# A change to a kernel

A Trainium2 kernel in Tile. Each change is traced through the code before it is run; then its result is given, and at the end why.

## The inputs

From the reference program:

~~~python
D_MODEL = 1024
BATCH = 1
SEQ = 1024
DEPTH = 1
DEC_BATCH = 1
DEC_SEQ = 1024
PAST_LEN = 128
HEAD_DIM = 64
A_HEADS = 8
A_KV = 2
B_HEADS = 8
B_KV = 2
A_WIDTH = A_HEADS * HEAD_DIM
B_WIDTH = B_HEADS * HEAD_DIM
WINDOW = 128
BLOCK = 128
N_META = 16
GRID_W = 64
ROPE_THETA = 10000.0
LN_EPS = 1e-5
RMS_EPS = 1e-6
NEG_INF = -1e30
ALPHA = (2.0 * DEPTH) ** 0.25
BETA = (8.0 * DEPTH) ** -0.25
IN_SPLITS = (A_HEADS * HEAD_DIM, A_KV * HEAD_DIM, A_KV * HEAD_DIM, A_WIDTH,
             B_HEADS * HEAD_DIM, B_KV * HEAD_DIM, B_KV * HEAD_DIM, B_WIDTH,
             D_MODEL, D_MODEL)
D_IN = sum(IN_SPLITS)
kernel_name = "hybrid_window_axial_gqa_encoder"
_drawn_inputs = setup_inputs
def setup_inputs(seed: int = 0) -> dict:
    key = jax.random.key(seed)
    ks = jax.random.split(key, 13)
    f32 = jnp.float32
    return {
        "x_prompt": jax.random.normal(ks[0], (BATCH, SEQ, D_MODEL), f32),
        "x_sample": jax.random.normal(ks[1], (DEC_BATCH, DEC_SEQ, D_MODEL), f32),
        "meta_tokens": jax.random.normal(ks[2], (N_META, D_MODEL), f32),
        "w_in": jax.random.normal(ks[3], (DEPTH, D_MODEL, D_IN), f32) * D_MODEL ** -0.5,
        "attn_a_sink": jax.random.normal(ks[4], (DEPTH, A_HEADS), f32) * 0.5,
        "q_norm_b": 1.0 + 0.02 * jax.random.normal(ks[5], (DEPTH, HEAD_DIM), f32),
        "k_norm_b": 1.0 + 0.02 * jax.random.normal(ks[6], (DEPTH, HEAD_DIM), f32),
        "w_branch_a": jax.random.normal(ks[7], (DEPTH, A_WIDTH, D_MODEL), f32) * (A_WIDTH ** -0.5 * BETA),
        "w_branch_b": jax.random.normal(ks[8], (DEPTH, B_WIDTH, D_MODEL), f32) * (B_WIDTH ** -0.5 * BETA),
        "w_out": jax.random.normal(ks[9], (DEPTH, D_MODEL, D_MODEL), f32) * (D_MODEL ** -0.5 * BETA),
        "ln_gain": 1.0 + 0.02 * jax.random.normal(ks[10], (DEPTH, D_MODEL), f32),
        "ln_bias": 0.02 * jax.random.normal(ks[11], (DEPTH, D_MODEL), f32),
    }
def setup_inputs(seed=0):
    import zlib
    import numpy as np
    out = dict(_drawn_inputs(seed))
    spreads = {}
    factors = {'meta_tokens': 8.0,
     'w_in': 4.794,
     'attn_a_sink': 8.0,
     'q_norm_b': 8.0,
     'k_norm_b': 8.0,
     'w_branch_a': 5.43,
     'w_branch_b': 8.0,
     'w_out': 4.8,
     'ln_gain': 2.919,
     'ln_bias': 2.83}
    for name, (base, spread) in spreads.items():
        noise = np.random.default_rng([zlib.crc32(name.encode()), seed]).standard_normal(out[name].shape)
        drawn = base * np.exp(spread * noise) if base else spread * noise
        out[name] = __import__('jax').numpy.asarray(drawn.astype(out[name].dtype))
    for name, factor in factors.items():
        out[name] = (out[name] * factor).astype(out[name].dtype)
    return out
~~~

## The kernel

This version passes the check below.

~~~python
from contextlib import ExitStack
import heapq
import math
import re
from types import SimpleNamespace
import numpy as np
import concourse.bass as bass
from concourse import mybir
from concourse._compat import with_exitstack
F32 = mybir.dt.float32
F32R = mybir.dt.float32r
BF16 = mybir.dt.bfloat16
I32 = mybir.dt.int32
AF = mybir.ActivationFunctionType
ALU = mybir.AluOpType
AX = mybir.AxisListType
PSUM = bass.MemoryType.PSUM
DRAM = bass.MemoryType.DRAM
P = 128
D = 1024
S = 1024
NT = S // P
KT = D // P
HD = 64
NH = 8
NKV = 2
G = 4
NM = 16
XF = 3
WF1 = 8
GSPLIT = 1
DELAY = {
    "pe": {"pe": 0.0, "act": 0.2, "dve": 0.2, "pool": 0.22, "dma": 0.2},
    "act": {"pe": 0.28, "act": 0.13, "dve": 0.15, "pool": 0.18, "dma": 0.18},
    "dve": {"pe": 0.26, "act": 0.13, "dve": 0.13, "pool": 0.16, "dma": 0.15},
    "pool": {"pe": 0.15, "act": 0.08, "dve": 0.09, "pool": 0.1, "dma": 0.15},
}
TABLES = {AF.Exp: "exp", AF.Tanh: "exp", AF.Sigmoid: "sigmoid"}
TABLE_LOAD = 1.28
DMA_ISSUE, DMA_START, DMA_DONE = 0.475, 1.1, 0.9
PB = (7, 3, 3)
KB = 5
BC, BR = 348, 116
NB = 3
OFF = (3, 3)
ROPE_TAGS = (("rq1", 1), ("rq2", 1), ("rqo", 2))
WSUB = (0, 1, 1, 1)
BOOST = {"rotate": 12, "silu": 12}
LN = (11.2, 18.0)
AT = ({"queries": 15.0, "scores": 8.0, "head": 1.0, "exps": 2.0, "part": 2.5},
      {"queries": 21.0, "scores": 6.0, "head": 4.0, "exps": 1.5, "part": 2.5})
ALPHA = 2.0 ** 0.25
SCALE = HD ** -0.5
NEG = -1e30
COL = {"qa": 0, "ka": 512, "za": 768, "qb": 1280, "kb": 1792, "zb": 2048, "ga": 2560, "gb": 3584}
def constants():
    def table(pos, dim):
        inv = (np.float32(10000.0) ** (-np.arange(0, dim, 2, dtype=np.float32) / np.float32(dim))).astype(np.float32)
        ang = pos.astype(np.float32)[:, None] * inv[None]
        return np.cos(ang), np.sin(ang)
    def ta(pos):
        c, s = table(pos, 64)
        return np.stack([np.concatenate([c, c], 1), np.concatenate([-s, s], 1)], 1)
    def tb(row, col):
        cr, sr = table(row, 32)
        cc, sc = table(col, 32)
        return np.stack([np.concatenate([cr, cr, cc, cc], 1), np.concatenate([-sr, sr, -sc, sc], 1)], 1)
    tok = np.arange(S)
    meta = np.arange(NM)
    tiles = lambda t: np.ascontiguousarray(t.reshape(NT, P, 2, HD).transpose(1, 0, 2, 3)).astype(np.float32)
    c = {}
    c["rope_a"] = tiles(ta(tok + NM))
    c["rope_b"] = tiles(tb(tok // 64, tok % 64))
    c["rope_ma"] = ta(meta).astype(np.float32)
    c["rope_mb"] = tb(meta - NM, meta - NM).astype(np.float32)
    m = np.zeros((P, 400), np.float32)
    q = np.arange(P)[:, None]
    k = np.arange(P)[None, :]
    m[:, 0:128] = np.where(k >= q, 0.0, -NEG)
    m[:, 272:400] = np.where(k <= q, 0.0, -NEG)
    c["mask"] = m
    c["ident"] = np.eye(P, dtype=np.float32)
    return c
class View:
    def __init__(self, buf, shape, dims, box, steps=()):
        self.buf, self.shape, self.dims, self.box, self.steps = buf, tuple(shape), dims, box, steps
    def _with(self, shape, dims, box, *step):
        return View(self.buf, shape, dims, box, self.steps + (step,))
    def __getitem__(self, idx):
        full = idx if isinstance(idx, tuple) else (idx,)
        full += (slice(None),) * (len(self.shape) - len(full))
        shape, dims, box = [], [], list(self.box)
        for i, n, r in zip(full, self.shape, self.dims):
            one = not isinstance(i, slice)
            l, h, _ = (i, i + 1, 1) if one else i.indices(n)
            if r is not None:
                box[r] = (box[r][0] + l, box[r][0] + h)
            if not one:
                shape.append(h - l)
                dims.append(r)
        return self._with(shape, dims, box, "__getitem__", (idx,), {})
    def rearrange(self, pattern, **sizes):
        left, right = (re.findall(r"\([^)]*\)|\S+", side) for side in pattern.split("->"))
        size, dim = dict(sizes), {}
        for group, n, r in zip(left, self.shape, self.dims):
            names = group.strip("()").split()
            known = [size[k] for k in names if k in size]
            for k in names:
                size.setdefault(k, n // math.prod(known))
                dim[k] = r if len(names) == 1 else None
        groups = [g.strip("()").split() for g in right]
        return self._with([math.prod(size[k] for k in g) for g in groups],
                          [dim[g[0]] if len(g) == 1 else None for g in groups], self.box, "rearrange", (pattern,), sizes)
    def bitcast(self, dtype):
        return self._with(self.shape, self.dims, self.box, "bitcast", (dtype,), {})
    def unsqueeze(self, i):
        put = lambda t, v: (*t[:i], v, *t[i:])
        return self._with(put(self.shape, 1), put(self.dims, None), self.box, "unsqueeze", (i,), {})
    def to_broadcast(self, shape):
        return self._with(shape, [None] * len(shape), self.box, "to_broadcast", (shape,), {})
    def real(self):
        ap = self.buf.real
        for name, a, k in self.steps:
            ap = getattr(ap, name)(*a, **k)
        return ap
class Buf:
    def __init__(self, make, space):
        self.make, self.space, self.real, self.uses, self.before, self.ring = make, space, None, [], (), None
        self.over, self.tag = False, None
class Op:
    def __init__(self, eng, name, a, k, cost, views):
        self.eng, self.name, self.a, self.k, self.cost, self.views = eng, name, a, k, cost, views
        self.deps, self.end, self.left, self.next, self.ready = {}, None, 0, [], 0.0
class Engine:
    def __init__(self, plan, real, name):
        self.plan, self.real, self.id = plan, real, name
    def __getattr__(self, name):
        return lambda *a, **k: self.plan.record(self, name, a, k)
class Plan:
    def __init__(self, nc):
        self.ops, self.rings, self.key = [], {}, 0.0
        self.engines = [Engine(self, e, n) for e, n in
                        ((nc.tensor, "pe"), (nc.scalar, "act"), (nc.vector, "dve"), (nc.gpsimd, "pool"), (nc.sync, "dma"))]
        self.free = {e.id: 0.0 for e in self.engines}
        self.bus, self.tables = 0.0, None
    def tile(self, pool, shape, dtype, tag=None, name=None, bufs=1, space="sbuf"):
        name = name or tag
        buf = Buf(lambda: pool.tile(shape, dtype, name=name, **({"tag": tag, "bufs": bufs} if tag else {})), space)
        if tag is None:
            buf.real = buf.make()
        else:
            ring = buf.ring = self.rings.setdefault((id(pool), tag), [])
            buf.tag = tag
            ring.append(buf)
            for o in ring[-1 - bufs:-bufs]:
                o.over = True
            buf.before = [u[0] for o in ring[-1 - bufs:-bufs] + ring[-2 - bufs:-1 - bufs] for u in o.uses]
        return View(buf, shape, range(len(shape)), [(0, n) for n in shape])
    def record(self, eng, name, a, k):
        outs = [k[n] for n in ("out", "accum_out") if n in k]
        if "out" not in k:
            outs.insert(0, a[0])
        views = [v for v in (*a, *k.values()) if isinstance(v, View)]
        op = Op(eng, name, a, k, self.price(eng.id, name, outs[0], views, k), views)
        op.key, op.tables = self.key, TABLES.get(k.get("func", a[2] if name == "activation" and len(a) > 2 else None))
        for v in views:
            assert not v.buf.over, "the slot of a tile is given away before its last use"
            w = any(v is o for o in outs)
            bank = v.buf.space == "psum"
            if w:
                op.deps.update(dict.fromkeys(v.buf.before))
            for d, box, dw in v.buf.uses:
                if d is not op and (bank and d.eng is not eng or (w or dw) and all(
                        l < y and x < h for (l, h), (x, y) in zip(v.box, box))):
                    op.deps[d] = None
        for v in views:
            v.buf.uses.append((op, v.box, any(v is o for o in outs)))
        self.ops.append(op)
    @staticmethod
    def price(eng, name, out, views, k):
        n = max(math.prod(v.shape[1:]) for v in views)
        o = math.prod(out.shape[1:])
        psum = any(v.buf.space == "psum" for v in views)
        if eng == "pe":
            return max(0.109, (o + 32) / 2400 + 0.0045)
        if eng == "act":
            extra = 0.095 * ("bias" in k) + 0.09 * ("accum_out" in k) + 0.12 * (out.shape[0] == 64 and len(out.shape) > 2)
            return (0.055 if psum else 0.095) + o / 1200 + extra
        if eng == "pool":
            return 0.06 + n / 960 if name == "affine_select" else 0.1 + n * 0.00217
        if eng == "dma":
            return math.prod(out.shape) * 4 / 360e3
        fast = not psum and (name == "tensor_copy" or name == "tensor_scalar" and n > 64)
        return 0.068 + n / (1920 if fast else 960)
    @staticmethod
    def delay(d, op):
        if d.eng.id == "dma":
            return DMA_DONE
        return DELAY[d.eng.id][op.eng.id]
    def issue(self):
        done = []
        wait = {e: [] for e in self.free}
        ready = {e: [] for e in self.free}
        for i, op in enumerate(self.ops):
            op.num = (op.key, i)
            for d in op.deps:
                if d.end is None:
                    d.next.append(op)
                    op.left += 1
                else:
                    op.ready = max(op.ready, d.end + self.delay(d, op))
            if not op.left:
                heapq.heappush(wait[op.eng.id], (op.ready, op.num))
        for _ in self.ops:
            t, e = min((self.free[e] if ready[e] else max(self.free[e], wait[e][0][0]), e)
                       for e in self.free if ready[e] or wait[e])
            while wait[e] and wait[e][0][0] <= t:
                heapq.heappush(ready[e], heapq.heappop(wait[e])[1])
            op = self.ops[heapq.heappop(ready[e])[1]]
            if op.tables not in (None, self.tables):
                self.tables = op.tables
                t += TABLE_LOAD
            self.free[e] = op.end = t + op.cost
            if e == "dma":
                self.free[e] = t + DMA_ISSUE
                op.end = self.bus = max(self.bus, t + DMA_START) + op.cost
            for n in op.next:
                n.ready = max(n.ready, op.end + self.delay(op, n))
                n.left -= 1
                if not n.left:
                    heapq.heappush(wait[n.eng.id], (n.ready, n.num))
            done.append(op)
        for op in done:
            for v in op.views:
                b = v.buf
                if b.real is None:
                    for o in b.ring[:b.ring.index(b) + 1]:
                        if o.real is None:
                            o.real = o.make()
            real = lambda v: v.real() if isinstance(v, View) else v
            getattr(op.eng.real, op.name)(*map(real, op.a), **{k: real(v) for k, v in op.k.items()})
        self.ops = []
@with_exitstack
def encoder(ctx, tc, d, out):
    plan = Plan(tc.nc)
    nc = SimpleNamespace(**dict(zip(("tensor", "scalar", "vector", "gpsimd", "sync"), plan.engines)))
    ctx.enter_context(tc.manual_schedule())
    dma = nc.sync.dma_start
    act = nc.scalar.activation
    tt = nc.vector.tensor_tensor
    ptt = nc.gpsimd.tensor_tensor
    mm = nc.tensor.matmul
    def pool(name, bufs, stack=ctx, space="sbuf", **k):
        if space != "sbuf":
            k["space"] = PSUM if space == "psum" else DRAM
        p = stack.enter_context(tc.tile_pool(name=name, bufs=bufs, **k))
        return SimpleNamespace(tile=lambda shape, dtype, tag=None, name=None, bufs=bufs: plan.tile(
            p, shape, dtype, tag, name, bufs, space))
    const = pool("const", 1)
    dram = pool("scratch", 1, space="dram")
    wp = pool("w", 1)
    xp = pool("x", 2)
    ps_b = pool("psb", 1, space="psum")
    def load(pool_, name, shape, src, **k):
        t = pool_.tile(shape, F32, name=name, **k)
        dma(t, src)
        return t
    ysc = [[dram.tile([P, 4, P], F32, name=f"ysc{b}_{i}") for i in range(2 * NT)] for b in range(2)]
    gsc = [[dram.tile([P, 512], F32, name=f"gsc{i}_{c}") for c in range(4)] for i in range(2 * NT)]
    xsc = [[dram.tile([P, KT, P], F32, name=f"xsc{i}_{e}") for e in range(2)] for i in range(2 * NT)]
    def misc():
        return bank("st", 2)
    def bank(tag, bufs, n=512):
        return ps_b.tile([P, n], F32, tag=tag, bufs=bufs)
    def rsqrt_steps(pool, x, n, rows, tag):
        y = pool.tile([P, n], F32, tag=tag + "y", name=tag + "y")[:rows]
        a = pool.tile([P, n], F32, tag=tag + "a", name=tag + "a")[:rows]
        ts, stt = nc.vector.tensor_scalar, nc.vector.scalar_tensor_tensor
        steps = [
            lambda: ts(out=y.bitcast(I32), in0=x.bitcast(I32), scalar1=1, scalar2=None, op0=ALU.logical_shift_right),
            lambda: ts(out=y.bitcast(I32), in0=y.bitcast(I32), scalar1=-1, scalar2=0x5F3759DF, op0=ALU.mult, op1=ALU.add),
        ]
        if n == 1:
            h = pool.tile([P, 1], F32, tag=tag + "h")[:rows]
            return y, steps + [lambda: ts(out=h, in0=x, scalar1=-0.5, scalar2=None, op0=ALU.mult)] + 3 * [
                lambda: stt(out=a, in0=y, scalar=h, in1=y, op0=ALU.mult, op1=ALU.mult),
                lambda: stt(out=y, in0=a, scalar=1.5, in1=y, op0=ALU.add, op1=ALU.mult),
            ]
        steps += 3 * [
            lambda: tt(out=a, in0=y, in1=y, op=ALU.mult),
            lambda: stt(out=a, in0=a, scalar=-0.5, in1=x, op0=ALU.mult, op1=ALU.mult),
            lambda: stt(out=y, in0=a, scalar=1.5, in1=y, op0=ALU.add, op1=ALU.mult),
        ]
        return y, steps
    def rsqrt(*args):
        y, steps = rsqrt_steps(*args)
        for step in steps:
            step()
        return y
    def weight(pool, src, kt, tag, sub=None):
        cols = src.shape[1]
        hi = pool.tile([P, kt, cols], F32R, tag=tag + "h")
        lo = pool.tile([P, kt, cols], F32R, tag=tag + "l")
        n = min(cols, 512)
        def piece(k, o):
            f = stage()
            dma(f, src[k * P:(k + 1) * P, o:o + n])
            act(hi[:, k, o:o + n], f, AF.Copy)
            (sub or tt)(out=lo[:, k, o:o + n], in0=f, in1=hi[:, k, o:o + n].bitcast(F32), op=ALU.subtract)
        return (hi, lo), [lambda k=k, o=o: piece(k, o) for o in range(0, cols, n) for k in range(kt)]
    def load_weight(*args, **k):
        w, pieces = weight(*args, **k)
        for piece in pieces:
            piece()
        return w
    def x_tile():
        return [xp.tile([P, KT, P], F32R, tag="x" + e) for e in "hl"]
    def load_x(src, x=None, k0=0, sub=None):
        hi, lo = x = x or x_tile()
        for k in range(0, src.shape[1], 4):
            f = xp.tile([P, 4, P], F32, tag="xf", bufs=XF)
            dma(f, src[:, k:k + 4])
            r = slice(k0 + k, k0 + k + 4)
            act(hi[:, r], f, AF.Copy)
            (sub or tt)(out=lo[:, r], in0=f, in1=hi[:, r].bitcast(F32), op=ALU.subtract)
        return x
    def keep_x(x, i):
        for t, o in zip(x, xsc[i]):
            dma(o, t.bitcast(F32))
    def kept_x(i):
        x = x_tile()
        for t, o in zip(x, xsc[i]):
            dma(t.bitcast(F32), o)
        return x
    def project(ps, x, w, kt, c0, n, start=True, stop=True):
        xh, xl = x
        wh, wl = w
        for k in range(kt):
            mm(ps, lhsT=xh[:, k], rhs=wh[:, k, c0:c0 + n], start=start and k == 0, stop=False)
            mm(ps, lhsT=xh[:, k], rhs=wl[:, k, c0:c0 + n], start=False, stop=False)
            mm(ps, lhsT=xl[:, k], rhs=wh[:, k, c0:c0 + n], start=False, stop=stop and k == kt - 1)
    def rope(pool, b, src, tab, nh, rows, tags):
        t1, t2, o = (pool.tile([P, nh, HD], F32, tag=tag, name="rope_" + tag, bufs=n)[:rows] for tag, n in tags)
        C, Sn = tab
        tt(out=t1, in0=src, in1=C.unsqueeze(1).to_broadcast([rows, nh, HD]), op=ALU.mult)
        nb, w = (1, 32) if b == 0 else (2, 16)
        s4 = src.rearrange("p h (b s w) -> p h b s w", b=nb, s=2)
        o4 = t2.rearrange("p h (b s w) -> p h b s w", b=nb, s=2)
        n4 = Sn.rearrange("p (b s w) -> p b s w", b=nb, s=2)
        for s in range(2):
            nb4 = n4[:, :, s].unsqueeze(1).to_broadcast([rows, nh, nb, w])
            tt(out=o4[:, :, :, s], in0=s4[:, :, :, 1 - s], in1=nb4, op=ALU.mult)
        if b:
            ptt(out=t1, in0=t1, in1=t2, op=ALU.add)
        def finish(rstd=None):
            if rstd is None:
                ptt(out=o, in0=t1, in1=t2, op=ALU.add)
            else:
                tt(out=o, in0=t1, in1=rstd.unsqueeze(2).to_broadcast([rows, nh, HD]), op=ALU.mult)
            return o
        return finish
    def rms_steps(pool, src, nh, rows, tag):
        sq = pool.tile([P, nh, HD], F32, tag=tag + "s", name=tag + "sq", bufs=1)[:rows]
        act(sq, src, AF.Square)
        ms = pool.tile([P, nh], F32, tag=tag + "ms", name=tag + "ms")[:rows]
        rstd, steps = rsqrt_steps(pool, ms, nh, rows, tag)
        steps = [lambda: nc.vector.reduce_sum(out=ms, in_=sq, axis=AX.X),
                 lambda: nc.vector.tensor_scalar(out=ms, in0=ms, scalar1=1.0 / HD, scalar2=1e-6, op0=ALU.mult, op1=ALU.add)] + steps
        return rstd, steps
    def w_in(c):
        return d["w_in"][:, c:c + 512]
    def gates(x, i, c, w, bank_, pool_, tag=("sg", 2), later=None):
        pg = bank(*bank_)
        project(pg, x, w, KT, 0, 512)
        sg = pool_.tile([P, 512], F32, tag=tag[0], name="sg", bufs=tag[1])
        def store(src=sg):
            act(sg, src, AF.Sigmoid)
            dma(gsc[i][c], sg)
        if later is None:
            store(pg)
        else:
            act(sg, pg, AF.Copy)
            later.append(store)
    GATE = [COL[n] + h for h in (0, 512) for n in ("ga", "gb")]
    ac_ctx, first = ExitStack(), ExitStack()
    ac = pool("ac", 1, ac_ctx)
    ws = pool("ws", 1, first)
    wk = pool("wk1", 2, first)
    stage = lambda: wk.tile([P, 512], F32, tag="wf", bufs=WF1)
    wkv, kv_pieces = weight(ws, d["wkv"], KT, "w2")
    x = x_tile()
    for k in (0, 4):
        load_x(d["xt"][0][:, k:k + 4], x, k)
        for piece in kv_pieces[k:k + 4]:
            piece()
    x1 = load_x(d["xt"][1])
    ident = load(const, "ident", [P, P], d["ident"])
    def rope_tile(b):
        return ac.tile([P, NT, 2, HD], F32, tag=f"rope{b}", bufs=1)
    def fold(o, src, g):
        rows, nt = src.shape[0], src.shape[1]
        ptt(out=o[:, :, 0], in0=src[:, :, 0], in1=g[:rows].unsqueeze(1).to_broadcast([rows, nt, HD]), op=ALU.mult)
        g4 = g[:rows].rearrange("p (b s w) -> p b s w", b=2, s=2)
        for t in range(nt):
            s4 = src[:, t, 1].rearrange("p (b s w) -> p b s w", b=2, s=2)
            o4 = o[:, t, 1].rearrange("p (b s w) -> p b s w", b=2, s=2)
            for s in range(2):
                ptt(out=o4[:, :, s], in0=s4[:, :, s], in1=g4[:, :, 1 - s], op=ALU.mult)
        return o
    gains = ac.tile([P, 2, HD], F32, name="gains")
    for i, n in enumerate(("qg", "kg")):
        dma(gains[:, i], d[n].to_broadcast([P, HD]))
    rope_a = rope_tile(0)
    dma(rope_a, d["rope_a"])
    rope_bk = rope_tile(1)
    dma(rope_bk, d["rope_b"])
    fold(rope_bk, rope_bk, gains[:, 1])
    scratch = lambda name, shape: [[dram.tile(shape, F32, name=f"{name}{b}{g}") for g in range(2)] for b in range(2)]
    kd = scratch("kd", [P, NKV, S])
    vd = scratch("vd", [S, NKV, P])
    vmd = dram.tile([NM, 2, NKV, P], F32, name="vmd")
    def keys_values(ps, rows, tabs, s1, vs):
        kps = [ps[:, b * 256:b * 256 + 128].rearrange("p (v e) -> p v e", v=NKV) for b in range(2)]
        vps = ps.rearrange("p (b c) -> p b c", b=2)[:, :, 128:256].rearrange("p b (v e) -> p b v e", v=NKV)
        rstd, steps = rms_steps(wk, kps[1], NKV, rows, "rq")
        rotated = [rope(wk, b, kps[b], tabs[b], NKV, rows, (ROPE_TAGS, (("ra1", 1), ("ra2", 1), ("rao", 2)))[b]) for b in range(2)]
        act(vs[:, :, :, 0:64], vps, AF.Copy)
        tt(out=vs[:, :, :, 64:128], in0=vps, in1=vs[:, :, :, 0:64].bitcast(F32), op=ALU.subtract)
        for step in steps:
            step()
        kd = [rotated[0](), rotated[1](rstd)]
        tr = bank("sx", 3)[:, 0:2 * P].rearrange("p (b t) -> p b t", b=2)[:, :, :rows]
        for b in range(2):
            nc.tensor.transpose(tr[:, b], kd[b].rearrange("p v e -> p (v e)"), ident[:rows, :rows])
        up, dn = slice(0, 64), slice(64, 128)
        act(s1[up, :, 0], tr[up], AF.Copy)
        act(s1[up, :, 1], tr[dn], AF.Copy)
        act(s1[dn, :, 1], tr[dn], AF.Copy)
        tt(out=s1[dn, :, 0], in0=tr[up], in1=s1[up, :, 0].bitcast(F32), op=ALU.subtract)
        tt(out=s1[dn, :, 1], in0=tr[dn], in1=s1[dn, :, 1].bitcast(F32), op=ALU.subtract)
    def meta():
        xm = xp.tile([P, KT, NM], F32, tag="xf", name="xm", bufs=XF)
        dma(xm, d["metat"])
        rope_m = [load(ac, "rope_ma", [NM, 1, 2, HD], d["rope_ma"].unsqueeze(1)),
                  load(ac, "rope_mb", [NM, 1, 2, HD], d["rope_mb"].unsqueeze(1))]
        fold(rope_m[1], rope_m[1], gains[:, 1])
        xm_ = [wk.tile([P, KT, NM], F32R, tag="xm" + e, bufs=1) for e in "hl"]
        nc.vector.tensor_copy(xm_[0], xm)
        tt(out=xm_[1], in0=xm, in1=xm_[0].bitcast(F32), op=ALU.subtract)
        psm = misc()[:NM]
        project(psm, xm_, wkv, KT, 0, 512)
        s1 = wk.tile([P, 2, NKV, P], F32R, tag="s1")[:, :, :, :NM]
        sv = wk.tile([P, 2, NKV, P], F32R, tag="sv")[:NM]
        keys_values(psm, NM, [(r[:, 0, 0], r[:, 0, 1]) for r in rope_m], s1, sv)
        nc.vector.tensor_copy(mk, s1[:, :, :, 0:NM].bitcast(F32))
        dma(vmd, sv.bitcast(F32))
    mk = ac.tile([P, 2, NKV, NM], F32R, name="mk")
    mask = ac.tile([P, 400], BF16, name="mask")
    nsink = ac.tile([P, NH], F32, name="nsink")
    def attention_constants():
        m = wk.tile([P, 512], F32, tag="sg", name="maskf")[:, 0:400]
        dma(m, d["mask"])
        nc.vector.tensor_copy(mask, m)
        dma(nsink, d["sink"].to_broadcast([P, NH]))
        nc.vector.tensor_scalar_mul(nsink, nsink, -1.0)
    wg = []
    w, late = {}, []
    wg[:] = [load_weight(p_, w_in(c), KT, tag) for p_, tag, c in ((ws, "w3", GATE[0]), (wp, "w1", GATE[1]))]
    for i in range(2 * NT):
        g, t = i // NT, i % NT
        nx = x
        ps = misc()
        keep_x(x, i)
        project(ps, x, wkv, KT, 0, 512)
        if i + 1 < 2 * NT:
            nx = load_x(d["xt"][i + 1]) if i else x1
        s1 = wk.tile([P, 2, NKV, P], F32R, tag="s1")
        sv = wk.tile([P, 2, NKV, P], F32R, tag="sv")
        keys_values(ps, P, [(r[:, t, 0], r[:, t, 1]) for r in (rope_a, rope_bk)], s1, sv)
        ts = slice(t * P, (t + 1) * P)
        for b in range(2):
            dma(kd[b][g][:, :, ts], s1[:, b].bitcast(F32))
            dma(vd[b][g][ts], sv[:, b].bitcast(F32))
        gates(x, i, 1, wg[1], ("o", 1), wk)
        if i == 2 * NT - 1:
            w[0, 1] = load_weight(wp, w_in(COL["za"]), KT, "w1")
        if i >= 2 * NT - 2:
            late.append(x)
        else:
            gates(x, i, 0, wg[0], ("pj", 1), wk)
        if i == 2:
            meta()
            attention_constants()
        if i == 4:
            w[0, 0] = load_weight(wp, w_in(COL["qa"]), KT, "w0")
        x = nx
    gates(late[0], 2 * NT - 2, 0, wg[0], ("pj", 1), wk)
    early = kept_x(0)
    gates(late[1], 2 * NT - 1, 0, wg[0], ("o", 1), wk)
    plan.issue()
    first.close()
    att = ExitStack()
    kvp = pool("kv", 3, att, reuse_waits="tile")
    wk = pool("wk", 2, att, reuse_waits="tile")
    stage = lambda: xp.tile([P, 4, P], F32, tag="xf", name="wf", bufs=XF).rearrange("p a b -> p (a b)")
    line = []
    def at(time, fn, boost=None):
        line.append((time, len(line), fn, BOOST.get(boost, 0.0)))
    chunks = {}
    def window(t):
        return max(t - 1, 0), min(t + 2, NT)
    def keys(b, c):
        if b:
            n = min(S - c * BC, BC)
            return [(False, c * BC, n)] + [(True, 0, NM)] * (c == NB - 1)
        lo, hi = window(c)
        return [(False, lo * P, (c + 1 - lo) * P), (True, 0, NM)] + [(False, (c + 1) * P, P)] * (hi > c + 1)
    def rows(b, c):
        return sum(n for *_, n in keys(b, c)) // (4 if b == 0 else 3) if b == 0 or c < NB - 1 else BR
    def chunk(b, g, e, c):
        if (b, g, e, c) not in chunks:
            at_ = 0
            if e:
                t = kvp.tile([P, 4, NKV, P], F32R, tag="v", name="v", bufs=4)
                r = rows(b, c)
                for meta_, i, m in keys(b, c):
                    while m:
                        j, o = divmod(at_, r)
                        k, w = (m // r * r, m // r) if o == 0 and m >= r else (min(m, r - o), 1)
                        src = vmd[0:NM, b] if meta_ else vd[b][g]
                        dst = t[o:o + k // w, j:j + w].bitcast(F32)
                        dma(dst, src[i:i + k].rearrange("(w p) v e -> p w v e", w=w))
                        at_, i, m = at_ + k, i + k, m - k
            else:
                t = kvp.tile([P, NKV, 400], F32R, tag="k", name="k", bufs=KB)
                for meta_, i, m in keys(b, c):
                    o = t[:, :, at_:at_ + m]
                    if meta_:
                        nc.gpsimd.tensor_copy(o, mk[:, b].bitcast(F32))
                    else:
                        dma(o.bitcast(F32), kd[b][g][:, :, i:i + m])
                    at_ += m
            chunks[b, g, e, c] = t
        return chunks[b, g, e, c]
    def block_proj(b, g, t, blk, t0, ln):
        ps = []
        def fetch():
            blk["x"] = early if (b, g, t) == (0, 0, 0) else kept_x(g * NT + t)
        def fill(which, i):
            if i == 0:
                ps.append(bank("o" if which and (b, g, t) == (0, 0, 0) else "pj", 1))
            xh, xl = blk["x"]
            wh, wl = w[b, which]
            mm(ps[-1], lhsT=xh[:, i], rhs=wh[:, i], start=i == 0, stop=False)
            mm(ps[-1], lhsT=xh[:, i], rhs=wl[:, i], start=False, stop=False)
            mm(ps[-1], lhsT=xl[:, i], rhs=wh[:, i], start=False, stop=i == KT - 1)
        def rotate():
            q3 = ps[0].rearrange("p (h e) -> p h e", h=NH)
            if b:
                blk["rstd"], blk["steps"] = rms_steps(wk, q3, NH, P, "rq")
            blk["rot"] = rope(wk, b, q3, (rqs[b][:, t, 0], rqs[b][:, t, 1]), NH, P, ROPE_TAGS)
        def rotated():
            blk["q"] = blk["rot"](blk.get("rstd")).rearrange("p h e -> p (h e)")
        def silu():
            z = blk["z"] = wk.tile([P, 512], F32, tag="z", name="z")
            act(z, ps[1], AF.Tanh, scale=0.5)
            nc.vector.scalar_tensor_tensor(out=z, in0=z, scalar=1.0, in1=ps[1], op0=ALU.add, op1=ALU.mult)
        at(t0 - 0.7 * ln, fetch, ("fetch", b))
        for k in range(KT):
            at(t0 + 0.5 + k * (ln * 0.7 - 0.5) / KT, lambda k=k: fill(0, k), ("fillq", b))
            at(t0 + ln + 0.2 + k * ln * 0.8 / KT, lambda k=k: fill(1, k), ("fillz", b))
        at(t0 + ln * 0.7 + 0.1, rotate, "rotate")
        if b:
            for i in range(13):
                at(t0 + ln * 0.7 + 1.0 + 0.35 * i, lambda i=i: blk["steps"][i](), ("rotated", b))
            at(t0 + ln * 0.7 + 6.0, rotated, ("rotated", b))
        else:
            at(t0 + ln * 0.7 + 0.5, rotated, ("rotated", b))
        at(t0 + ln + ln * 0.8 + 0.2, silu, "silu")
    up, dn = slice(0, 64), slice(64, 128)
    def queries(kvh, blk, s):
        tr = bank("tr", 1).rearrange("p (c q) -> p c q", c=4)[:, 0:2]
        for c in range(2):
            nc.tensor.transpose(tr[:, c], blk["q"][:, (2 * kvh + c) * P:(2 * kvh + c + 1) * P], ident)
        q1 = s["q1"] = wk.tile([P, 512], F32R, tag="q1", name="q1", bufs=3)
        q2 = s["q2"] = wk.tile([P, 512], F32R, tag="q2", name="q2", bufs=3)
        nc.gpsimd.memset(q2[dn].bitcast(F32), 0.0)
        q1p = q1.rearrange("p (c s q) -> p c s q", c=2, s=2)
        q2p = q2.rearrange("p (c s q) -> p c s q", c=2, s=2)
        act(q1p[up, :, 0], tr[up], AF.Copy, scale=-SCALE)
        act(q1p[dn, :, 1], tr[dn], AF.Copy, scale=-SCALE)
        act(q1p[dn, :, 0], tr[up], AF.Copy, scale=-SCALE)
        act(q1p[up, :, 1], tr[dn], AF.Copy, scale=-SCALE)
        for i, r in enumerate((up, dn)):
            nc.vector.scalar_tensor_tensor(out=q2p[up, :, i], in0=tr[r], scalar=-SCALE, in1=q1p[r, :, i].bitcast(F32),
                                           op0=ALU.mult, op1=ALU.subtract)
    def gather(s):
        o4 = s["o"].rearrange("p (a s q) -> p a s q", a=2, s=2)
        oc = wk.tile([P, 2, P], F32, tag="oc", name="oc", bufs=1)
        yu = s["yu"] = wk.tile([P, 2, P], F32, tag="yu", name="yu", bufs=1)
        act(oc[up], o4[dn, :, 0], AF.Copy)
        act(oc[dn], o4[up, :, 1], AF.Copy)
        tt(out=yu[up], in0=o4[up, :, 0], in1=oc[up], op=ALU.add)
        tt(out=yu[dn], in0=o4[dn, :, 1], in1=oc[dn], op=ALU.add)
    def scale_z(kvh, blk, s):
        rs = s["rs"][:, :, 0]
        nc.vector.reciprocal(rs, rs)
        zr = s["zr"] = wk.tile([P, G, HD], F32, tag="zr", name="zr", bufs=1)
        ptt(out=zr, in0=blk["z"].rearrange("p (h e) -> p h e", h=NH)[:, kvh * G:(kvh + 1) * G],
            in1=rs.unsqueeze(2).to_broadcast([P, G, HD]), op=ALU.mult)
    def gate(b, g, t, kvh, s):
        tr = bank("tr", 1)
        for c in range(2):
            nc.tensor.transpose(tr[:, c * P:(c + 1) * P], s["zr"][:, 2 * c:2 * c + 2].rearrange("p h e -> p (h e)"), ident)
        y = wk.tile([P, 2, P], F32, tag="y", name="y")
        nc.vector.scalar_tensor_tensor(out=y, in0=tr[:, 0:256].rearrange("p (c q) -> p c q", c=2), scalar=0.5,
                                       in1=s["yu"], op0=ALU.mult, op1=ALU.mult)
        dma(ysc[b][g * NT + t][:, 2 * kvh:2 * kvh + 2], y)
    def unit(b, g, t, kvh, blk, t0, ln):
        cs = list(range(NB)) if b else [t]
        n = [sum(m for *_, m in keys(b, c)) for c in cs]
        r = rows(b, t if b == 0 else 0)
        np_ = [-(-m // r) for m in n]
        parts = [(i, j) for i, m in enumerate(np_) for j in range(m)]
        m0 = 0 if t > 0 else P
        heads = slice(kvh * G, (kvh + 1) * G)
        s = {"p": {}, "part": {}}
        def scores(h):
            if h == 0:
                s["mn"] = wk.tile([P, G, NB], F32, tag="mn", name="mn", bufs=4)
                s["nb"] = wk.tile([P, G], F32, tag="nb", name="nb", bufs=4)
                s["rs"] = wk.tile([P, G, NB], F32, tag="rs", name="rs", bufs=4)
            s["sx", h] = []
            for i, c in enumerate(cs):
                sx = bank("sx", 3)[:, 0:n[i]]
                s["sx", h].append(sx)
                k = chunk(b, g, 0, c)[:, kvh, 0:n[i]]
                for q in "q1", "q2":
                    mm(sx, lhsT=s[q][:, h * P:(h + 1) * P], rhs=k, start=q == "q1", stop=q == "q2")
            for i, sx in enumerate(s["sx", h]):
                mn = s["mn"][:, h, i:i + 1]
                if b:
                    nc.vector.tensor_reduce(out=mn, in_=sx, op=ALU.min, axis=AX.X)
                else:
                    p = s["p"][h, 0] = wk.tile([P, 400], F32, tag=f"p{h if h < 3 else kvh}", name="p", bufs=PB[0])
                    nc.vector.tensor_tensor_reduce(
                        out=p[:, 0:n[i]], in0=sx, in1=mask[:, m0:m0 + n[i]], op0=ALU.add, op1=ALU.min,
                        scale=1.0, scalar=3e38, accum_out=mn)
        def shift(h):
            mn, nb, stt = s["mn"], s["nb"], nc.vector.scalar_tensor_tensor
            if b:
                stt(out=nb[:, h:h + 1], in0=mn[:, h, 0:1], scalar=mn[:, h, 1:2], in1=mn[:, h, 2:3], op0=ALU.min, op1=ALU.min)
            elif h == 1 or h == 3:
                hs = slice(h - 1, h + 1)
                tt(out=nb[:, hs], in0=mn[:, hs, 0], in1=nsink[:, kvh * G + h - 1:kvh * G + h + 1], op=ALU.min)
        def exps(h):
            for i, sx in enumerate(s["sx", h]):
                if b:
                    s["p"][h, i] = wk.tile([P, 400], F32, tag=f"p{i}", name="p", bufs=PB[0])
                p = s["p"][h, i][:, 0:n[i]]
                act(p, sx if b else p, AF.Exp, scale=-1.0, bias=s["nb"][:, h:h + 1], accum_out=s["rs"][:, h, i:i + 1])
        def sinks():
            se = wk.tile([P, G], F32, tag="se", name="se")
            ptt(out=se, in0=s["nb"], in1=nsink[:, heads], op=ALU.subtract)
            act(se, se, AF.Exp)
            ptt(out=s["rs"][:, :, 0], in0=s["rs"][:, :, 0], in1=se, op=ALU.add)
        def sums():
            for i in (1, 2):
                ptt(out=s["rs"][:, :, 0], in0=s["rs"][:, :, 0], in1=s["rs"][:, :, i], op=ALU.add)
        def part(k):
            i, j = parts[k]
            m = min(r, n[i] - j * r)
            st = bank("st", 2)[0:m]
            for h in range(G):
                nc.tensor.transpose(st[:, h * P:(h + 1) * P], s["p"][h, i][:, j * r:j * r + m], ident)
            ph = wk.tile([P, 512], F32R, tag="ph", name="ph", bufs=PB[1])[0:m]
            pl = wk.tile([P, 512], F32R, tag="pl", name="pl", bufs=PB[2])[0:m]
            s["part"][k] = ph, pl
            act(ph, st, AF.Copy)
            tt(out=pl, in0=st, in1=ph.bitcast(F32), op=ALU.subtract)
        def values(k):
            if k == 0:
                s["o"] = bank("o", 1)
            i, j = parts[k]
            m = min(r, n[i] - j * r)
            v = chunk(b, g, 1, cs[i])[0:m, j, kvh]
            for e, p in enumerate(s["part"][k]):
                mm(s["o"], lhsT=v, rhs=p, start=k + e == 0, stop=k + e == len(parts))
        T = AT[b]
        at(t0 - T["queries"], lambda: queries(kvh, blk, s), ("queries", b))
        for h in range(G):
            th = t0 - T["scores"] - T["head"] * (G - 1 - h)
            at(th, lambda h=h: scores(h), ("scores", b))
            at(th + 1.0, lambda h=h: shift(h), ("shift", b))
            at(th + T["exps"] + (0 if b or h % 2 else T["head"]), lambda h=h: exps(h), ("exps", b))
        at(t0 - T["scores"] + 4.0, sums if b else sinks, ("sums", b))
        slot = ln / len(parts)
        for k in range(len(parts)):
            at(t0 + k * slot - T["part"], lambda k=k: part(k), ("part", b))
            at(t0 + k * slot, lambda k=k: values(k), ("values", b))
        at(t0 + ln - slot + 0.45, lambda: gather(s), ("gather", b))
        at(t0 + ln + 2.4, lambda: scale_z(kvh, blk, s), ("scale_z", b))
        at(t0 + ln + 5.0, lambda: gate(b, g, t, kvh, s), ("gate", b))
    rope_bq = rope_tile(1)
    dma(rope_bq, d["rope_b"])
    fold(rope_bq, rope_bq, gains[:, 0])
    rqs = [rope_a, rope_bq]
    def weight_b(i, t0):
        c = COL[("qb", "zb")[i]]
        pieces = []
        def piece(k):
            if k == 0:
                w[1, i], pieces[:] = weight(wp, w_in(c), KT, f"w{i}", (None, ptt)[WSUB[i]])
            pieces[k]()
        for k in range(KT):
            at(t0 + 0.9 * k, lambda k=k: piece(k))
    clock, last = 0.0, LN[0]
    for b in range(2):
        for g in range(2):
            for t in range(NT):
                blk = {}
                ln = LN[b or g == 1 and t == NT - 1]
                block_proj(b, g, t, blk, clock - min(3, 2.6 + 0.2 * t if b > g else 3) * last, last)
                for kvh in range(NKV):
                    unit(b, g, t, kvh, blk, clock + kvh * ln, ln)
                if (b, g) == (0, 1) and t == NT - 2:
                    weight_b(0, clock - 3.0)
                    weight_b(1, clock + 2 * ln - 11)
                nb, ng = (b, g + 1) if g == 0 else (b + 1, 0)
                if nb < 2 and t == NT - 1:
                    for e in range(2):
                        for c in range(NB if nb else 2):
                            at(clock + ln * ((0, 0.1, 1), (0, 1.4, 1.75))[e][c], lambda e=e, c=c, nb=nb, ng=ng: chunk(nb, ng, e, c))
                clock, last = clock + 2 * ln, ln
    for time, _, fn, boost in sorted(line, key=lambda e: e[:2]):
        plan.key = time - boost
        fn()
    plan.key = 1e6
    raw = []
    wg = [load_weight(wp, w_in(GATE[2 + i]), KT, f"w{i}", (None, ptt)[WSUB[2 + i]]) for i in range(2)]
    x = kept_x(0)
    for i in range(2 * NT):
        nx = kept_x(i + 1) if i + 1 < 2 * NT else None
        for c in range(2):
            if i <= GSPLIT:
                gates(x, i, 2 + c, wg[c], ("pj", 1), wk, (ROPE_TAGS + (("rqs", 1),))[2 * i + c], raw)
            else:
                gates(x, i, 2 + c, wg[c], ("st", 2), wk)
        x = nx
        if i == GSPLIT:
            plan.key = 2e6
            for store in raw:
                store()
            plan.issue()
            att.close()
            ac_ctx.close()
            wd = pool("wd", 1, reuse_waits="tile")
            wk = pool("wk3", 2, reuse_waits="tile")
            stage = lambda: wk.tile([P, 512], F32, tag="wf", bufs=4)
            wb = [weight(wd, d[n], 4, n) for n in ("wba", "wbb")]
            lnp = [wk.tile([P, D], F32, name=n, bufs=1) for n in ("ln_gain", "ln_bias")]
            pieces = [p for _, ps in wb for p in ps]
            wb = [u for u, _ in wb]
        if i > GSPLIT:
            for p in pieces[:2]:
                p()
            pieces = pieces[2:]
    for p in pieces:
        p()
    wo = [load_weight(wp, d["w_out"][:, c * 512:(c + 1) * 512], KT, f"w{c}") for c in range(2)]
    for t, n in zip(lnp, ("ln_gain", "ln_bias")):
        dma(t, d[n].to_broadcast([P, D]))
    def load_y(i):
        y = x_tile()
        for b in range(2):
            load_x(ysc[b][i], y, 4 * b)
        sg = wk.tile([P, 4, 512], F32, tag="sg")
        for c in range(4):
            dma(sg[:, c], gsc[i][c])
        return y, sg
    nxt = load_y(0)
    for i in range(2 * NT):
        y, sg = nxt
        mh, ml = (wk.tile([P, KT, P], F32R, tag="m" + e, bufs=1) for e in "hl")
        xr = wk.tile([P, D], F32, tag="xr")
        us = [bank("pj", 1), bank("o", 1), bank("sx", 3), bank("sx", 3)]
        for c in range(4):
            half, b = c // 2, c % 2
            project(us[c], [t[:, 4 * b:4 * b + 4] for t in y], wb[b], 4, half * 512, 512)
        for c in range(4):
            tt(out=sg[:, c], in0=us[c], in1=sg[:, c], op=ALU.mult)
        if i + 1 < 2 * NT:
            nxt = load_y(i + 1)
        dma(xr, d["xtok"][i * P:(i + 1) * P])
        for half in range(2):
            m = sg[:, 2 * half]
            ptt(out=m, in0=m, in1=sg[:, 2 * half + 1], op=ALU.add)
            tr = bank("tr", 1) if half else bank("sx", 3)
            for c in range(4):
                nc.tensor.transpose(tr[:, c * P:(c + 1) * P], m[:, c * P:(c + 1) * P], ident)
            r = slice(4 * half, 4 * half + 4)
            tr = tr.rearrange("p (c q) -> p c q", c=4)
            act(mh[:, r], tr, AF.Copy)
            tt(out=ml[:, r], in0=tr, in1=mh[:, r].bitcast(F32), op=ALU.subtract)
        stats = wk.tile([P, 2, 6], F32, tag="stats")
        for c in range(2):
            pw = misc()
            project(pw, (mh, ml), wo[c], KT, 0, 512)
            xc = xr[:, c * 512:(c + 1) * 512]
            nc.vector.scalar_tensor_tensor(out=xc, in0=xc, scalar=ALPHA, in1=pw, op0=ALU.mult, op1=ALU.add)
            nc.vector.bn_stats(out=stats[:, c], in_=xc)
        mv = wk.tile([P, 2], F32, tag="mv")
        nc.vector.bn_aggr(out=mv, in_=stats)
        nc.vector.tensor_scalar(out=mv[:, 1:2], in0=mv[:, 1:2], scalar1=1e-5, scalar2=None, op0=ALU.add)
        stt = nc.vector.scalar_tensor_tensor
        stt(out=xr, in0=xr, scalar=mv[:, 0:1], in1=lnp[0], op0=ALU.subtract, op1=ALU.mult)
        rstd = rsqrt(wk, mv[:, 1:2], 1, P, "ln")
        for c in range(2):
            cs = slice(c * 512, (c + 1) * 512)
            stt(out=xr[:, cs], in0=xr[:, cs], scalar=rstd, in1=lnp[1][:, cs], op0=ALU.mult, op1=ALU.add)
            dma(out[i // NT][0, (i % NT) * P:(i % NT + 1) * P, cs], xr[:, cs])
    plan.issue()
_OUTS = [((1, 1024, 1024), "float32"), ((1, 1024, 1024), "float32")]
def kernel(**inputs):
    import concourse.bacc as _bacc
    import concourse.tile as _tile
    from concourse import mybir as _mybir
    from concourse.bass_utils import run_bass_kernel_spmd as _run
    a = {n: np.asarray(v) for n, v in inputs.items()}
    xs = np.concatenate([a["x_prompt"][0], a["x_sample"][0]], 0)
    arrs = {
        "xt": xs.reshape(2 * NT, P, KT, P).transpose(0, 3, 2, 1),
        "xtok": xs,
        "metat": a["meta_tokens"].reshape(NM, KT, P).transpose(2, 1, 0),
        "w_in": a["w_in"][0],
        "wkv": np.concatenate([a["w_in"][0][:, c:c + 256] for c in (COL["ka"], COL["kb"])], 1),
        "sink": a["attn_a_sink"],
        "qg": a["q_norm_b"],
        "kg": a["k_norm_b"],
        "wba": a["w_branch_a"][0],
        "wbb": a["w_branch_b"][0],
        "w_out": a["w_out"][0],
        "ln_gain": a["ln_gain"],
        "ln_bias": a["ln_bias"],
        **constants(),
    }
    nc = _bacc.Bacc("TRN2", target_bir_lowering=False, num_devices=1)
    arrays, args = {}, {}
    for name, v in arrs.items():
        v = np.ascontiguousarray(v)
        arrays[f"in_{name}_dram"] = v
        args[name] = nc.dram_tensor(f"in_{name}_dram", v.shape, _mybir.dt.from_np(v.dtype), kind="ExternalInput").ap()
    outs = []
    for i, (shape, dtype) in enumerate(_OUTS):
        dt = _mybir.dt.from_np(np.dtype(dtype))
        outs.append(nc.dram_tensor(f"out_{i}_dram", shape, dt, kind="ExternalOutput").ap())
    with _tile.TileContext(nc) as tc:
        encoder(tc, args, outs)
    r = _run(nc, [arrays], core_ids=[0])
    return tuple(r.results[0][f"out_{i}_dram"] for i in range(len(_OUTS)))
~~~

## The check

Each version is built for the chip and then run in the instruction-level simulator with its race detector on. The run must end, and the outputs must be finite and agree with the reference within bounds. A version can fail by a data race, a semaphore race, a deadlock, NaN or inf, wrong values, a read of memory that it has not written, or a refusal by the build. The simulator fills memory that was never written with NaN and refuses most reads of bytes that still belong to an earlier tile. Tile gives a tile its slot at its first write; tiles of one tag take their slots in the order in which the code first writes them, while other ready work may be reordered; a deadlock over slots is found when the kernel is built. The race detector takes semaphore waits and drains, with what follows from them, as order. Queue order serves between TensorE's matmuls and transposes, except in the row-tile case below; on another engine it does not order a compute instruction's write after an earlier compute instruction's read, whatever the distance. It also counts as data races, when nothing orders them, two engines on one PSUM bank and 32-partition quadrant, reads included; two matmuls from different row tiles of one tiling mode into one bank and quadrant; and two Pool instructions in which different Q7 cores both read or both write the same 16 partitions, the cores being counted from each operand's start partition. A wait on an engine's compute instruction covers its earlier compute instructions. Most reads of SBUF or PSUM bytes last written under another tensor's name are refused, padding included.

## Change 1, to the kernel above

~~~diff
--- before.py
+++ after.py
@@ -45,10 +45,11 @@
 OFF = (3, 3)
 ROPE_TAGS = (("rq1", 1), ("rq2", 1), ("rqo", 2))
 WSUB = (0, 1, 1, 1)
-BOOST = {"rotate": 12, "silu": 12}
+BOOST = {"rotate": 12, "silu": 12, ("fillq", 0): -1.4, ("fillq", 1): 3.7, ("fillz", 0): -3.9, ("fillz", 1): 4.15, ("values", 0): -0.1,
+         ("values", 1): -1.8}
 LN = (11.2, 18.0)
-AT = ({"queries": 15.0, "scores": 8.0, "head": 1.0, "exps": 2.0, "part": 2.5},
-      {"queries": 21.0, "scores": 6.0, "head": 4.0, "exps": 1.5, "part": 2.5})
+AT = ({"queries": 22.0, "scores": 8.0, "head": 0.7, "exps": 1.85, "part": 2.5},
+      {"queries": 22.2, "scores": 6.0, "head": 4.25, "exps": 4.05, "part": 1.65})
 ALPHA = 2.0 ** 0.25
 SCALE = HD ** -0.5
 NEG = -1e30
~~~

### Trace

1. The diff, in order.
 - `BOOST` gains keys for `("fillq", b)`, `("fillz", b)` and `("values", b)`. It feeds only `plan.key = time - boost`.
 - `AT[0]`: queries 15.0 to 22.0, head 1.0 to 0.7, exps 2.0 to 1.85. Tiles touched: q1/q2 (3 slots), p0..p2 (7), sx (3 banks), mn/nb/rs (4).
 - `AT[1]`: queries 21.0 to 22.2, head 4.0 to 4.25, exps 1.5 to 4.05, part 2.5 to 1.65. Same tags, plus ph/pl and st.

2. BOOST. Recording follows `sorted(line, key=lambda e: e[:2])`, which uses the raw time. The boost only ranks ready operations in `issue`, after `op.left` has reached zero. Data and slot dependencies (`buf.before`) are kept, so the boosts reorder ready work and nothing else. The AT times, however, decide program order.

3. Does `queries` come before `blk["q"]` exists? For b=0, block projection starts at clock-33.6, so `rotated` is at clock-33.6+7.84+0.5 = clock-25.26, and queries for kvh 0 is at clock-22. For (1,0,0), start is clock-46.8 and `rotated` is at +18.6, clock-28.2, against clock-22.2. Later b=1 blocks, from t=2, have clock-35.4. Each query finds its q.

4. Are q1/q2 and rqo lost too soon? In b=0, the unit three later allocates q1 at t0-22+33.6 = t0+11.6; the last score is at t0-8. In b=1 it is t0+31.8 against t0-6. The rqo tile of a b=0 block is retired two rotates later, at clock+19.14, and its last query is clock+11.2-22 = clock-10.8. Nothing trips `assert not v.buf.over` there.

5. b=0 order inside a unit: scores at t0-10.1, -9.4, -8.7, -8.0. `shift(1)` is at -8.4, and exps 0 and 1 are both about -7.55. `shift(3)` is at -7.0, exps 2 and 3 about -6.15. `sinks` is at t0-8+4 = t0-4.0, after every exps, and `part(0)` at t0-2.5. This order holds.

6. b=1, sx banks. Scores are at t0-18.75, -14.5, -10.25, -6.0, three banks each. Exps follow at +4.05: t0-14.7, -10.45, -6.2, -1.95. Each exps precedes the next scores by 0.2; the next unit starts at t0-0.75. The three banks are released in time.

7. b=1, p tiles: seven slots, four per unit, allocated in exps. Head 0's tile is retired by the next unit's head 3, at t0+16.05. Nine parts (348, 348, 344 keys in rows of 116) with slot 2.0 put the last `part` at t0+16-1.65 = t0+14.35, earlier. `part(0)` at t0-1.65 follows exps(3) at t0-1.95, so `s["p"][3, 0]` exists.

8. b=1, `sums`. Its line is `at(t0 - T["scores"] + 4.0, sums if b else sinks, ...)`: t0-6+4 = t0-2.0. Exps(3) is th+4.05 with th = t0-6: t0-1.95. Does `sums` now come before the last exps? Yes, by 0.05 in every b=1 unit; before the change exps(3) stood at t0-4.5.

9. Consequence. `sums` runs `ptt(out=rs[:,:,0], in0=rs[:,:,0], in1=rs[:,:,i])` over all four heads. Only `exps(h)` writes `rs[:, h, i:i+1]` through `accum_out`, so `rs[:, 3, 0:3]` of this tile has no writer when `sums` is recorded. `record` adds dependencies only on earlier recorded uses; exps(3) then becomes dependent on `sums`, because its accumulator box overlaps what `sums` wrote. The inverted order is therefore fixed, whatever the boosts do.

10. What the first b=1 unit reads: columns of head 3 in a fresh `rs` tile, one of four slots. Column 0 there was last written by a b=0 tile; columns 1 and 2 are not written by any b=0 `rs` tile. Both are stale or unwritten for this tile, so the read is refused. Were it allowed, exps(3) would overwrite column 0 with chunk 0's sum alone, giving a wrong denominator for heads 3 and 7.

11. Remaining place: the k ring (5) at the change to (1,1). New chunk 2 is allocated at clock+17.25, and the last old score is clock+12. No early retirement.

12. Forecast: the slots, banks and query order hold. The certain fault is `sums` placed ahead of exps(3) in branch b. The first effect met is a read of `rs` bytes this tile has not written, ahead of the wrong sums that would follow.

Verdict before the run: it reads memory that it has not written, or goes out of bounds (chance of passing: 3 in 100).

### Result

The version read memory that it had not written, or went out of bounds.

~~~text
RuntimeError: Attempt to read data for sbuf tensor rs_7534 (id: 1246) accessed memory that's potentially conflicting with
  - rs_6908 (line 149, id: 1123)
~~~

## Trying a fix

Steps 8 to 10 found this. `sums` reads head 3 of the `rs` tile, likely rs_7534 (id 1246), before `exps(3)` writes it; rs_6908 (line 149, id 1123) is likely the slot's earlier tile. `sums` must follow the last `exps`.

~~~diff
--- before.py
+++ after.py
@@ -695,5 +695,5 @@
             at(th + 1.0, lambda h=h: shift(h), ("shift", b))
             at(th + T["exps"] + (0 if b or h % 2 else T["head"]), lambda h=h: exps(h), ("exps", b))
-        at(t0 - T["scores"] + 4.0, sums if b else sinks, ("sums", b))
+        at(t0 - T["scores"] + max(4.0, T["exps"] + 0.1), sums if b else sinks, ("sums", b))
         slot = ln / len(parts)
         for k in range(len(parts)):
~~~

In branch b `sums` moves to t0-1.85, after `exps(3)` at t0-1.95 and long before `scale_z` at t0+20.4, so all twelve sums are written first. `sinks` stays at t0-4.0. No tile or slot is added, and the failing version already got through the ring asserts and into the run. The remaining risk is a later fault in branch b that the early stop hid; the counts of q, p, k and bank slots show none. Chance of passing: 88 in 100.

The patched version passed the check.

The run confirms the order: with `sums` recorded after `exps(3)` in branch b, the refusal is gone and no second fault shows; the patched version was not run on a chip. The patch cures the fault and keeps every value of the change. It moves only the `sums` line in branch b, to 0.15 later in the plan. The same `max` also guards `sinks`, which stays at t0-4.0, and the printed code shows no other place to mend.

## Why change 1 failed

The deciding rule comes from `record` and the check: an operation gets dependencies only on uses recorded before it, so a reader recorded ahead of its writer is not made to wait, and most reads of bytes that the tile has not written, this one included, are refused. In the passing kernel the same `+ 4.0` line was protected by `"exps": 1.5`, which put `exps(3)` at t0-4.5, ahead of `sums` at t0-2.0.

By the code a chip would be harmed (not run): stale bytes enter the sum, and `exps(3)` later overwrites column 0 with one chunk's sum, leaving a wrong denominator.

The trace in hindsight. The forecast was right. Step 8 decided it, and steps 9 and 10 carried it to the unwritten read. Recounted and holding: step 3 (queries after `rotated`), step 6 (the sx banks), step 7 (the last `part` before the p tile is retired) and step 11 (the k ring); the patched version, which keeps all these times, passed. The result settles the kind of refusal and the `rs` tag. That the first b=1 unit is the one refused stays likely, since the message gives only tile names. The wrong denominator in step 10 was not run, because the refusal came first.

To carry over. When a timing constant moves a producer in a schedule where recording order creates the dependencies, recompute, in each branch, every consumer whose time does not move with it, such as one placed by `+ 4.0`. A reader recorded before its writer gets no dependency on it, and later ready-order sorting cannot repair that.
